# A change to a kernel

A Trainium2 kernel in Tile. Each change is traced through the code before it is run; then its result is given, and at the end why.

## The inputs

From the reference program:

~~~python
D_MODEL = 1024
BATCH = 1
SEQ = 1024
DEPTH = 1
GRID_W = 64
CTX_LEN = 256
N_MOD = 6
FNET_GROUPS = 8
FNET_GROUP_DIM = 64
FNET_WIDTH = FNET_GROUPS * FNET_GROUP_DIM
RET_HEADS = 8
RET_DK = 64
RET_DV = 64
RET_QK_WIDTH = RET_HEADS * RET_DK
RET_V_WIDTH = RET_HEADS * RET_DV
RET_CHUNK = 128
RET_DECAY_BASE = 5.0
IN_WIDTH = FNET_WIDTH + 2 * RET_QK_WIDTH + 2 * RET_V_WIDTH
IN_SPLITS = (FNET_WIDTH, FNET_WIDTH + RET_QK_WIDTH, FNET_WIDTH + 2 * RET_QK_WIDTH,
             FNET_WIDTH + 2 * RET_QK_WIDTH + RET_V_WIDTH)
MIX_WIDTH = FNET_WIDTH + RET_V_WIDTH
ROPE_BASE = 10000.0
N_EXPERTS = 32
TOP_K = 4
D_EXPERT = D_MODEL
SWIGLU_LIMIT = 7.0
SWIGLU_ALPHA = 1.702
MOE_BLOCK = 128
NORM_EPS = 1e-6
kernel_name = "hybrid_fnet_retention_moe_dit"
_first_inputs = setup_inputs
_narrow_inputs = setup_inputs
~~~

## The kernel

This version passes the check below. Parts that the changes do not touch are left out, as marked.

~~~python
from collections import defaultdict, deque
from contextlib import ExitStack
import numpy as np
import concourse.bass as bass
import concourse.tile as tile
from concourse import mybir
F32 = mybir.dt.float32
F32R = mybir.dt.float32r
BF = mybir.dt.bfloat16
I32 = mybir.dt.int32
U32 = mybir.dt.uint32
AF = mybir.ActivationFunctionType
OP = mybir.AluOpType
AX = mybir.AxisListType
PS = bass.MemoryType.PSUM
EPS = 1e-6
D = 1024
NT = 8
NCT = 2
NE = 32
# ... lines 21 to 27 left out
ALPHA = 1.702
NRAW = 5
def whole(r):
    return 2 if CAPS[r] <= 140 else 1
BY_LOAD = [192, 176, 168, 162, 162, 156, 152, 150, 148, 146, 142, 140, 138, 136, 134, 132,
           130, 128, 128, 126, 122, 120, 118, 114, 112, 110, 108, 108, 104, 104, 92, 84]
ORDER = list(range(32))
CAPS = [BY_LOAD[q] for q in ORDER]
CMAX = max(BY_LOAD)
C7 = float(7.0 * ALPHA / (1.0 + np.exp(-7.0 * ALPHA)))
MAXB = 64
LN2 = float(np.log(2.0))
def constants():
# ... lines 41 to 53 left out
    cc, sc = np.cos(a) / 256, np.sin(a) / 256
    c["chan"] = np.stack([np.block([[cc, z], [z, cc]]), np.block([[sc, z], [z, sc]])], axis=1)
    pos = np.arange(1024)
# ... lines 57 to 63 left out
    misc = np.zeros((128, 5, 128))
# ... lines 65 to 70 left out
    cols = np.zeros((128, 8))
# ... lines 72 to 76 left out
    cols[:, 5] = i % 32
    cols[:, 6] = 1024 + i
    cols[:, 7] = i
    caps = np.asarray(CAPS)[i % 32]
# ... lines 81 to 91 stand in the diff
        self.nc, self.tc, self.T = nc, tc, T
        self.dump, self.upto = dump, upto
    def dumpt(self, name, t):
        if self.dump is not None and name in self.dump:
# ... lines 96 to 108 left out
    def build(self):
        nc, tc, T = self.nc, self.tc, self.T
        with ExitStack() as es:
            const = es.enter_context(tc.tile_pool(name="const", bufs=1))
# ... lines 113 to 115 left out
            nc.sync.dma_start(sc[:, :, 1], T["c_ctx"].rearrange("(p k) -> p k", k=8))
            self.sc = sc
            misc = const.tile([128, 5, 128], F32, name="misc")
            nc.scalar.dma_start(misc, T["misc"])
# ... lines 120 to 127 stand in the diff
            self.m5c = const.tile([128, 8], F32, name="m5c")
# ... lines 129 to 147 stand in the diff
        nc, tc, T = self.nc, self.tc, self.T
        ident, cols, misc = self.ident, self.cols, self.misc
        with ExitStack() as es:
            p1 = es.enter_context(tc.tile_pool(name="p1", bufs=1))
            up = es.enter_context(tc.tile_pool(name="up", bufs=1))
            sm = es.enter_context(tc.tile_pool(name="sm", bufs=2))
            pm = es.enter_context(tc.tile_pool(name="pm", bufs=4, space=PS))
            pt = es.enter_context(tc.tile_pool(name="pt", bufs=2, space=PS))
            po = es.enter_context(tc.tile_pool(name="po", bufs=2, space=PS))
            with tc.manual_schedule():
                self.mixing(p1, up, sm, pm, pt, po)
    def mixing(self, p1, up, sm, pm, pt, po):
        nc, T = self.nc, self.T
        ident, cols, misc = self.ident, self.cols, self.misc
        def unit(dt=F32):
            return up.tile([128, 512], dt, name="u", bufs=NU)
# ... lines 164 to 167 left out
        def bank(pool=pm, name="mm"):
            return pool.tile([128, 512], F32, name=name)
# ... lines 170 to 173 left out
        def a4(ap):
            return ap.rearrange("p (a n) -> p a n", a=4)
        def wide(col, n):
            return col.unsqueeze(2).to_broadcast([128, col.shape[1], n])
# ... lines 178 to 184 left out
        slots, fill = defaultdict(list), deque()
        self.tick, self.credit, self.rate = 0, 0.0, 0.0
        def at(n, f):
            slots[self.tick + n].append(f)
# ... lines 189 to 208 left out
        def product(ps, lhs, rhs, late=0):
# ... lines 210 to 233 left out
        def stream(src, use, gate=99):
# ... lines 235 to 254 left out
        def weights(src, gate, scale=None, order=range(8)):
# ... lines 256 to 259 left out
                    def upper():
                        p.append(unit(F32R))
                        if s is None:
                            nc.scalar.activation(p[0], raw, AF.Copy)
                        else:
                            nc.scalar.activation(p[0], raw, AF.Copy, scale=s)
                    def lower():
                        hi, lo = p[0], half()
                        if s is None:
                            nc.vector.tensor_sub(lo, raw, hi)
                        else:
                            nc.vector.scalar_tensor_tensor(lo, raw, s, hi, op0=OP.mult, op1=OP.subtract)
                        got.append((hi, lo))
# ... lines 273 to 281 left out
        nc.scalar.dma_start(lg, bcast(T["ret_decay"], 0, 16))
        rows = p1.tile([68, 128], F32, name="rows")
        for name, r0, n in (("mod_b", 0, 48), ("norm_w", 48, 16), ("ret_norm_w", 64, 4)):
            nc.scalar.dma_start(rows[r0:r0 + n, :], bass.AP(tensor=T[name].tensor, offset=T[name].offset, ap=[[128, n], [1, 128]]))
# ... lines 286 to 291 stand in the diff
        nc.vector.tensor_copy(scr[:, :, 0:2], sc)
        nc.vector.tensor_sub(scr[:, :, 2:4], sc, scr[:, :, 0:2])
        sel = p1.tile([4, 2], F32, name="sel")
        nc.vector.tensor_add(sel, ident[0:4, 0:2], ident[0:4, 2:4])
        ps = bank(pt, "tr")
# ... lines 297 to 302 left out
        xT = [[None, None] for _ in range(8)]
        cT = [None] * 4
        src = {}
        def load(t):
            src[t] = pair()
            row = T["x"][0, t * 128:(t + 1) * 128, :] if t < NT else T["ctx"][0, (t - NT) * 128:(t - NT + 1) * 128, :]
            for hf in range(2):
                nc.sync.dma_start(src[t][hf], row[:, hf * 512:(hf + 1) * 512])
# ... lines 311 to 373 left out
                    stage["ps"] = pm.tile([4, 512], F32, name="mm")
# ... lines 375 to 391 left out
        mcol = po.tile([128, 16, 2], F32, name="po")
# ... lines 393 to 450 left out
        modc = p1.tile([128, 4, 8], F32, name="modc")
# ... lines 452 to 454 left out
                ps = pt.tile([128, 4], F32, name="tr")
# ... lines 456 to 486 left out
        def turn4(x, evac):
            ps = bank(pt, "tr")
            for a in range(4):
                nc.tensor.transpose(ps[:, a * 128:(a + 1) * 128], x[:, a * 128:(a + 1) * 128], ident)
            return evac(ps)
        rope = p1.tile([128, NT, 2, 32], F32, name="rope")
        nc.scalar.dma_start(rope, T["rope"])
        rw = p1.tile([128, 8, NE], F32, name="rw")
        nc.scalar.dma_start(rw, T["router_w"][0].rearrange("(k p) n -> p k n", p=128))
        rb = p1.tile([128, NE], F32, name="rb")
# ... lines 497 to 585 left out
        order = [NT, NT + 1] + list(range(NT))
# ... lines 587 to 702 left out
        for t in range(NT - 1, -1, -1):
# ... lines 704 to 708 left out
            gs[t] = unit()
            nc.scalar.activation(gs[t], ps, AF.Silu)
        begin(wf, 4, 0.2, 40)
# ... lines 712 to 717 stand in the diff
                if q is None or q[2] != 99:
                    break
                fill.remove(q)
                q[1]()
            nc.vector.tensor_mul(modc[:, 2, :], modc[:, 2, :], colv[:, 56:64])
            nc.vector.tensor_copy(self.m5c, modc[:, 3, :])
        def spread(c, hf):
# ... lines 725 to 731 stand in the diff
        for t in (0, 4, 1, 5, 2, 6, 3, 7):
            ps = proj(wf, t)
# ... lines 734 to 767 left out
        for ct in range(4):
            cs = slice(ct * 128, (ct + 1) * 128)
            U, V = unit(), unit()
            for par in range(2):
                ps = bank()
                product(ps, [(eo[k, par][0][:, cs], eo[k, par][1][:, cs]) for k in range(4)], dft[4 * par:4 * par + 4])
                nc.scalar.activation(U[:, par * 256:par * 256 + 256], ps[:, 0:256], AF.Copy)
                nc.vector.tensor_copy(V[:, par * 256:par * 256 + 256], ps[:, 256:512])
# ... lines 776 to 781 stand in the diff
        for ct in range(4):
            nc.vector.tensor_copy(fr[ct][1][:, 0:1], ps[:, ct:ct + 1])
# ... lines 784 to 789 left out
        def norm2(t, x):
            h2 = pair()
            rs = self.rms(sm, x, pair2())
            for hf in range(2):
# ... lines 794 to 810 stand in the diff
        def again(t):
# ... lines 812 to 817 stand in the diff
                again(t + 1)
            c0 = (t % 4) * 128
# ... lines 820 to 822 left out
            for hf in range(2):
# ... lines 824 to 828 left out
                nc.vector.tensor_add(x[hf], x[hf], tmp)
                nc.sync.dma_start(self.acc[t * 128:(t + 1) * 128, hf * 512:(hf + 1) * 512], x[hf])
# ... lines 831 to 971 stand in the diff
        nc.vector.tensor_copy(dst[..., 0], src)
        nc.vector.tensor_sub(r1, src, dst[..., 0])
        nc.vector.tensor_copy(dst[..., 1], r1)
        nc.vector.tensor_sub(dst[..., 2], r1, dst[..., 1])
# ... lines 976 to 993 stand in the diff
            for t in range(NT):
                a = self.ep.tile([128, D], F32, name="rows")
                nc.sync.dma_start(a, self.acc[t * 128:(t + 1) * 128, :])
                o = self.ep.tile([128, D], F32, name="orow", bufs=2)
                ss = self.es_.tile([128, 3], F32, name="ss")
                nc.scalar.activation(o, a, AF.Square, accum_out=ss[:, 0:1])
# ... lines 1000 to 1009 stand in the diff
                return
# ... lines 1011 to 1022 stand in the diff
        def upper(g, a):
            if g < len(G):
                parts[g, a] = self.upper(raw[g, a], G[g][1] < 4)
        def lower(g, a):
            if g < len(G):
# ... lines 1028 to 1063 stand in the diff
                rows[r, b] = self.ep.tile([128, D], F32, name="rows")
                nc.gpsimd.indirect_dma_start(out=rows[r, b][0:m, :], out_offset=None, in_=self.Hd, in_offset=bass.IndirectOffsetOnAxis(ap=idx[0:m, :], axis=0))
        def turn(r):
# ... lines 1067 to 1069 left out
            X[r] = self.ep.tile([128, 8, 2 * n], F32R, name="xT", bufs=1)
# ... lines 1071 to 1082 left out
        def finish(r):
# ... lines 1084 to 1086 left out
            def step(b, m, idx, gate, h):
                if h == 0:
                    out[b] = self.ep.tile([128, D], F32, name="orow", bufs=2)
                ps = self.px.tile([128, 4, 128], F32, name="px")
                for k in range(4):
                    nc.tensor.transpose(ps[0:m, k, :], Y[r][:, 4 * h + k, b * 128:b * 128 + m], self.ident)
                def rest():
                    nc.scalar.activation(out[b][0:m, h * 512:(h + 1) * 512], ps[0:m].rearrange("p a n -> p (a n)"), AF.Copy, scale=gate[0:m, :])
                    if h:
                        nc.gpsimd.indirect_dma_start(out=self.acc, out_offset=bass.IndirectOffsetOnAxis(ap=idx[0:m, :], axis=0), in_=out[b][0:m, :], in_offset=None, compute_op=OP.add)
# ... lines 1097 to 1122 stand in the diff
                af = self.ep.tile([128, 8, n], F32, name="af", bufs=1)
                side = finish(r - 1)
            if c == 4:
                Y[r] = self.ep.tile([128, 8, n], F32, name="yT", bufs=1)
            def second(ps, i, j, ks):
                first, last = 0 in ks, 7 in ks
# ... lines 1129 to 1135 left out
            for a in range(2):
                rest = [side.pop(0)() for _ in range(min(len(side), 2 if c >= 4 else 1))]
                if len(pss) <= a:
                    pss.append(self.ph.tile([128, 2, 512], F32, name="ph"))
# ... lines 1140 to 1146 left out
                        pss.append(self.ph.tile([128, 2, 512], F32, name="ph"))
# ... lines 1148 to 1169 left out
                late = stages[2:]
# ... lines 1171 to 1173 left out
                    for j in (0, 1):
                        second(pss[0], j, j, range(6, 8))
                    side = turn(r + 1)
# ... lines 1177 to 1182 stand in the diff
                sels[r + 4] = select(r + 4)
            if c == 5 and r + 2 < NE:
                gather(r + 2)
# ... lines 1186 to 1195 left out
        ps = self.px.tile([128, 4, 128], F32, name="px")
# ... lines 1197 to 1221 left out
    def yout(self, ps, j0, yT, n, bias, parted=4):
# ... lines 1223 to 1239 left out
    def upper(self, raw, pairs):
        hi = self.wp.tile(list(raw.shape), F32R, name="hi", bufs=5)
        self.nc.scalar.activation(self.views(hi, pairs, True), self.views(raw, pairs, False), AF.Copy)
        return hi
    def lower(self, raw, hi, pairs):
        lo = self.wp.tile(list(raw.shape), BF, name="lo", bufs=4)
        self.nc.vector.tensor_sub(self.views(lo, pairs, True), self.views(raw, pairs, False), self.views(hi, pairs, True))
        return hi, lo
# ... lines 1248 to 1255 left out
        nc, T = self.nc, self.T
        xT, blocks = fetched
        w1 = T["expert_w1"][0][bass.ds(e, 1)].rearrange("a (k p) n -> (a p) k n", p=128)
        w2 = T["expert_w2"][0][bass.ds(e, 1)].rearrange("a (k p) n -> (a p) k n", p=128)
        def load(src, c, pairs):
            out = []
            for a in range(2):
                raw = self.wp.tile([128, 4, 512], F32, name="raw", bufs=NRAW)
                nc.sync.dma_start(raw, src[:, 4 * a:4 * a + 4, c * 512:(c + 1) * 512])
                out.append(self.lower(raw, self.upper(raw, pairs), pairs))
            return out
# ... lines 1267 to 1271 left out
                ps = self.ph.tile([128, 2, 512], F32, name="ph")
# ... lines 1273 to 1280 left out
                ps = self.ph.tile([128, 2, 512], F32, name="ph")
# ... lines 1282 to 1285 left out
        for b, (m, idx, inf) in enumerate(blocks):
            o = self.ep.tile([128, D], F32, name="orow", bufs=2)
            for g in range(2):
                ps = self.px.tile([128, 4, 128], F32, name="px")
# ... lines 1290 to 1294 left out
        nc, cols = self.nc, self.cols
        xT = self.ep.tile([128, 8, 2 * n], F32R, name="xT", bufs=1)
        ip = self.px.tile([128, 8], F32, name="px")
        for t in range(NT):
            nc.tensor.matmul(ip[:, 0:6], sel[:, t, :], aux(t), start=t == 0, stop=t == NT - 1)
        inf = self.es_.tile([128, 8], F32, name="info")
        idx = self.es_.tile([128, 1], I32, name="idxo")
# ... lines 1302 to 1307 left out
        rows = self.ep.tile([128, D], F32, name="rows")
# ... lines 1309 to 1312 left out
    def overflow(self):
        nc, tc, T = self.nc, self.tc, self.T
        cnt = nc.values_load(self.nblk[0:1, 0:1], min_val=0, max_val=MAXB)
        with tc.For_i(0, cnt, 1) as b:
            par = self.es_.tile([128, 4], F32, name="par")
            nc.sync.dma_start(par, self.tab[bass.ds(b, 1), :].to_broadcast([128, 4]))
# ... lines 1319 to 1325 stand in the diff
                nc.vector.tensor_mul(tmp, src, oh[:, None, :].to_broadcast([128, NT, NE]))
                nc.vector.tensor_reduce(pc[:, i, :], tmp, axis=AX.X, op=OP.add)
            nc.vector.tensor_scalar(pc[:, 0, :], pc[:, 0, :], par[:, 1:2], None, op0=OP.subtract)
# ... lines 1329 to 1343 stand in the diff
def kernel(**inputs):
    import concourse.bacc as bacc
# ... lines 1346 to 1348 left out
    T = {n: nc.dram_tensor(f"in_{n}_dram", arrays[f"in_{n}_dram"].shape, F32, kind="ExternalInput").ap() for n in INPUTS}
    for n, a in constants().items():
        arrays[f"const_{n}"] = a
        T[n] = nc.dram_tensor(f"const_{n}", a.shape, F32, kind="ExternalInput").ap()
# ... lines 1353 to 1357 left out
~~~

## The check

Each version is built for the chip and then run in the instruction-level simulator with its race detector on. The run must end, and the outputs must be finite and agree with the reference within bounds. A version can fail by a data race, a semaphore race, a deadlock, NaN or inf, wrong values, a read of memory that it has not written, or a refusal by the build. The simulator fills memory that was never written with NaN and refuses most reads of bytes that still belong to an earlier tile. Tile gives a tile its slot at its first write; tiles of one tag take their slots in the order in which the code first writes them, while other ready work may be reordered; a deadlock over slots is found when the kernel is built.

## Change 1, to the kernel above

~~~diff
--- before.py
+++ after.py
@@ -81,11 +81,7 @@
     cols = np.concatenate([cols, caps[:, None], i[:, None] + 1024, i[:, None] + 1152], axis=1)
     c["cols"] = cols
     c["caps"] = np.tile(np.asarray(CAPS)[None], (128, 1))
-    rows = np.zeros((128, 3, 256))
-    rows[:, 0] = 1 + np.arange(256)[None]
-    rows[:, 1] = np.arange(256)[None] % 32
-    rows[:, 2] = np.tile(ORDER, 8)[None]
-    c["rows"] = rows
+    c["rows"] = np.tile(np.concatenate([np.arange(32), 1 + np.arange(CMAX), np.tile(ORDER, 4)])[None], (128, 1))
     return {k: np.ascontiguousarray(v, dtype=np.float32) for k, v in c.items()}
 class K:
     def __init__(self, nc, tc, T, dump=None, upto=None):
@@ -120,8 +116,9 @@
             cols = const.tile([128, 11], F32, name="cols")
             nc.scalar.dma_start(cols, T["cols"])
             self.misc, self.cols = misc, cols
-            self.iota = const.tile([128, NE], F32, name="iota")
-            nc.scalar.dma_start(self.iota, T["rows"][:, 1, 0:NE])
+            rows = const.tile([128, NE + CMAX + 128], F32, name="rows")
+            nc.scalar.dma_start(rows, T["rows"])
+            self.iota, self.places, self.order = rows[:, 0:NE], rows[:, NE:NE + CMAX], rows[:, NE + CMAX:]
             self.mhalf = const.tile([128, 8], F32, name="mhalf")
             nc.vector.memset(self.mhalf, -0.5)
             self.ident = misc[:, 0, :]
@@ -129,19 +126,16 @@
             self.M = const.tile([128, NT, NE], BF, name="M")
             self.G = const.tile([128, NT, NE], F32, name="G")
             self.Mc = const.tile([128, NT + 1, NE], BF, name="Mc")
+            self.onb = const.tile([128, 128], BF, name="onb")
+            self.tri = const.tile([128, 128], BF, name="tri")
             dram = es.enter_context(tc.tile_pool(name="dram", bufs=1, space=bass.MemoryType.DRAM))
             self.Hd = dram.tile([1280, D], F32, name="Hd")
             self.acc = dram.tile([1280, D], F32, name="acc")
+            self.biasd = dram.tile([128, NE, 24], F32, name="biasd")
             self.tab = dram.tile([128, 4], F32, name="tab")
             self.tabi = dram.tile([128, 1], I32, name="tabi")
             self.mixer()
             if self.upto == "mixer":
-                return
-            self.late = es.enter_context(tc.tile_pool(name="late", bufs=1))
-            self.rowsc = self.late.tile([128, 3, 256], F32, name="rowsc")
-            nc.scalar.dma_start(self.rowsc, T["rows"])
-            self.routing()
-            if self.upto == "routing":
                 return
             self.moe()
     def mixer(self):
@@ -286,6 +280,8 @@
         ones = p1.tile([128, 128], F32, name="ones")
         nc.gpsimd.memset(ones, 1.0)
         nc.gpsimd.memset(self.Mc[:, 0, :], 0.0)
+        nc.gpsimd.memset(self.onb, 1.0)
+        nc.gpsimd.tensor_copy(self.tri, misc[:, 3, :])
         sc = self.sc
         nc.scalar.activation(sc, sc, AF.Silu)
         scr = p1.tile([128, 8, 4], F32R, name="scr")
@@ -712,6 +708,7 @@
         dft = weights(T["dft"], 4)
         eo, zlo = {}, {}
         diag = {}
+        rsum = p1.tile([128, NE], F32, name="rsum")
         def ended():
             while loads or fill:
                 q = waiting()
@@ -725,7 +722,37 @@
             d = diag[c, hf] = unit()
             for q in range(4):
                 nc.vector.tensor_scalar(d[:, q * 128:(q + 1) * 128], ident, modc[:, c, 4 * hf + q:4 * hf + q + 1], None, op0=OP.mult)
+        bx = []
+        def bload():
+            for ap, n in ((T["expert_b1"][0], 4), (T["expert_b2"][0], 2)):
+                for q in range(n):
+                    bx.append(unit())
+                    nc.scalar.dma_start(bx[-1][0:NE, :], ap[:, q * 512:(q + 1) * 512])
+        def biases():
+            ps = [bank(pt, "tr").rearrange("p (j e) -> p j e", e=NE) for _ in range(2)]
+            for j in range(24):
+                if j < 16:
+                    jj = j % 8
+                    u = bx[jj // 2][0:NE, jj % 2 * 256 + j // 8:jj % 2 * 256 + 256:2]
+                else:
+                    u = bx[j // 4][0:NE, j % 4 * 128:j % 4 * 128 + 128]
+                nc.tensor.transpose(ps[j // 16][:, j % 16, :], u, ident[0:NE, 0:NE])
+            for q in range(2):
+                es = slice(16 * q, 16 * q + 16)
+                dst = unit()[:, 0:384].rearrange("p (e j) -> p e j", e=16)
+                dj = dst.rearrange("p e j -> p j e")
+                nc.scalar.activation(dj[:, 0:8, :], ps[0][:, 0:8, es], AF.Copy)
+                nc.vector.tensor_scalar(dj[:, 8:16, :], ps[0][:, 8:16, es], 1.0, None, op0=OP.add)
+                nc.vector.scalar_tensor_tensor(dj[:, 16:24, :], ps[1][:, 0:8, es], ALPHA, self.m5c.unsqueeze(2).to_broadcast([128, 8, 16]), op0=OP.mult, op1=OP.mult)
+                nc.sync.dma_start(self.biasd[:, es, :], dst)
+        def router():
+            u = unit()[:, 0:256].rearrange("p (k e) -> p k e", k=8)
+            nc.vector.tensor_mul(u, rw, wide(modc[:, 1, :], NE))
+            nc.vector.tensor_reduce(rsum, u.rearrange("p k e -> p e k"), axis=AX.X, op=OP.add)
+            nc.vector.tensor_mul(rw, rw, wide(modc[:, 2, :], NE))
+        at(10, bload)
         at(13, ended)
+        at(14, router)
         for c in range(3):
             for hf in range(2):
                 at(18 + 5 * (2 * c + hf), lambda c=c, hf=hf: spread(c, hf))
@@ -776,6 +803,10 @@
             nc.vector.tensor_copy(nyq[:, ct:ct + 1], V[:, 0:1])
             nc.vector.memset(V[:, 0:1], 0.0)
             at(2, lambda ct=ct, U=U, V=V: channels(ct, U, V))
+        biases()
+        ps = bank(po, "po")
+        nc.tensor.matmul(ps[:, 0:NE], ones, rsum, start=True, stop=True)
+        nc.vector.tensor_add(rb, rb, ps[:, 0:NE])
         flush()
         ps = pm.tile([128, 4], F32, name="mm")
         nc.tensor.matmul(ps, chan[:, 0, :], nyq, start=True, stop=True)
@@ -794,17 +825,17 @@
                 nc.vector.scalar_tensor_tensor(h2[hf], x[hf], rs, modr[2][hf], op0=OP.mult, op1=OP.mult)
                 nc.vector.tensor_add(h2[hf], h2[hf], modr[1][hf])
                 nc.sync.dma_start(self.Hd[t * 128:(t + 1) * 128, hf * 512:(hf + 1) * 512], h2[hf])
-            h2T = [None, None]
+            xT = [None, None]
             def turn(g):
                 def evac(ps):
-                    h2T[g] = a4(unit())
-                    nc.scalar.activation(h2T[g], a4(ps), AF.Copy)
-                turn4(h2[g], evac)
+                    xT[g] = a4(unit())
+                    nc.scalar.activation(xT[g], a4(ps), AF.Copy)
+                turn4(x[g], evac)
             def route():
                 lps = bank(po, "po")[:, 0:NE]
                 for k in range(8):
-                    nc.tensor.matmul(lps, h2T[k // 4][:, k % 4, :], rw[:, k, :], start=k == 0, stop=k == 7)
-                self.top4(t, lps, rb, sm)
+                    nc.tensor.matmul(lps, xT[k // 4][:, k % 4, :], rw[:, k, :], start=k == 0, stop=k == 7)
+                self.top4(t, lps, rs, rb, sm)
             for n, f in ((5, lambda: turn(0)), (6, lambda: turn(1)), (8, route)):
                 at(n, f)
         xs = {}
@@ -812,6 +843,11 @@
             xs[t] = pair()
             for hf in range(2):
                 nc.scalar.dma_start(xs[t][hf], T["x"][0, t * 128:(t + 1) * 128, hf * 512:(hf + 1) * 512])
+        z = unit()
+        nc.gpsimd.memset(z, 0.0)
+        for dst in (self.Hd, self.acc):
+            for a in range(4):
+                nc.scalar.dma_start(dst[1024 + a // 2 * 128:1152 + a // 2 * 128, (a % 2) * 512:(a % 2) * 512 + 512], z)
         again(0)
         for t in range(NT):
             if t + 1 < NT:
@@ -831,141 +867,125 @@
             norm2(t, x)
         flush()
         self.dumpt("G", self.G)
-    def top4(self, t, lps, rb, sm):
+    def top4(self, t, lps, rs, rb, sm):
         nc = self.nc
         lo = sm.tile([128, NE], F32, name="lo")
-        nc.vector.tensor_add(lo, lps, rb)
+        nc.vector.scalar_tensor_tensor(lo, lps, rs, rb, op0=OP.mult, op1=OP.add)
         v8 = sm.tile([128, 8], F32, name="v8")
         i8 = sm.tile([128, 8], U32, name="i8")
         nc.vector.max(v8, lo)
         nc.vector.max_index(i8, v8, lo)
         i8f = sm.tile([128, 4], F32, name="i8f")
         nc.vector.tensor_copy(i8f, i8[:, 0:4])
+        oh = sm.tile([128, 4, NE], F32, name="oh")
+        nc.vector.tensor_tensor(oh, self.iota[:, None, :].to_broadcast([128, 4, NE]), i8f.unsqueeze(2).to_broadcast([128, 4, NE]), op=OP.is_equal)
+        mf = sm.tile([128, NE], F32, name="mf")
+        nc.vector.tensor_reduce(mf, oh.rearrange("p k e -> p e k"), axis=AX.X, op=OP.add)
+        nc.vector.tensor_copy(self.M[:, t, :], mf)
+        nc.vector.tensor_add(self.Mc[:, t + 1, :], self.Mc[:, t, :], mf)
         nv = sm.tile([128, 3], F32, name="nv")
         nc.vector.tensor_scalar(nv[:, 0:1], v8[:, 0:1], -1.0, None, op0=OP.mult)
         e4 = sm.tile([128, 4], F32, name="e4")
         nc.scalar.activation(e4, v8[:, 0:4], AF.Exp, bias=nv[:, 0:1], accum_out=nv[:, 1:2])
         nc.vector.reciprocal(nv[:, 2:3], nv[:, 1:2])
         nc.vector.tensor_scalar(e4, e4, nv[:, 2:3], None, op0=OP.mult)
-        oh = sm.tile([128, 4, NE], F32, name="oh")
-        nc.vector.tensor_tensor(oh, self.iota[:, None, :].to_broadcast([128, 4, NE]), i8f.unsqueeze(2).to_broadcast([128, 4, NE]), op=OP.is_equal)
-        mf = sm.tile([128, NE], F32, name="mf")
-        nc.vector.tensor_reduce(mf, oh.rearrange("p k e -> p e k"), axis=AX.X, op=OP.add)
-        nc.vector.tensor_copy(self.M[:, t, :], mf)
         nc.vector.tensor_mul(oh, oh, e4.unsqueeze(2).to_broadcast([128, 4, NE]))
         nc.vector.tensor_reduce(self.G[:, t, :], oh.rearrange("p k e -> p e k"), axis=AX.X, op=OP.add)
-        nc.vector.tensor_add(self.Mc[:, t + 1, :], self.Mc[:, t, :], self.M[:, t, :])
-    def routing(self):
-        nc, tc, T = self.nc, self.tc, self.T
-        const, misc, cols = self.late, self.misc, self.cols
-        ident = self.ident
+    def routing(self, rp):
+        nc, T = self.nc, self.T
+        const, misc, cols, ident = self.late, self.misc, self.cols, self.ident
         self.prk = const.tile([128, NT, NE], F32, name="prk")
         self.grk = const.tile([128, NT, NE], F32, name="grk")
         self.aux = const.tile([128, NT, NE, 6], BF, name="aux")
         self.eid = const.tile([1, NE], I32, name="eid")
-        self.bias = const.tile([128, 24, NE], F32, name="bias")
         self.nblk = const.tile([1, 1], I32, name="nblk")
-        with ExitStack() as es:
-            rp = es.enter_context(tc.tile_pool(name="rp", bufs=1))
-            ps = es.enter_context(tc.tile_pool(name="rps", bufs=4, space=PS))
-            psb = es.enter_context(tc.tile_pool(name="rpb", bufs=1, space=PS))
-            tri = rp.tile([128, 128], BF, name="tri")
-            nc.vector.tensor_copy(tri, misc[:, 3, :])
-            onb = rp.tile([128, 128], BF, name="onb")
-            nc.vector.memset(onb, 1.0)
-            b1 = rp.tile([NE, 2 * D], F32, name="b1")
-            nc.scalar.dma_start(b1, T["expert_b1"][0])
-            b2 = rp.tile([NE, D], F32, name="b2")
-            nc.scalar.dma_start(b2, T["expert_b2"][0])
-            mc4 = rp.tile([128, 4, NE], BF, name="mc4")
-            nc.vector.tensor_copy(mc4, self.Mc[:, NT:NT + 1, :].to_broadcast([128, 4, NE]))
-            cnt = ps.tile([128, 512], F32, name="q")
-            nc.tensor.matmul(cnt[:, 0:NE], onb, self.Mc[:, NT, :], start=True, stop=True)
-            cntc = ps.tile([128, 512], F32, name="q")
-            nc.tensor.matmul(cntc[:, 0:1], mc4.rearrange("p a e -> p (a e)"), onb[:, 0:1], start=True, stop=True)
-            pos = ps.tile([128, 512], F32, name="q")
-            nc.tensor.matmul(pos[:, 0:256], tri, self.M.rearrange("p t e -> p (t e)"), start=True, stop=False)
-            nc.tensor.matmul(pos[:, 0:256], onb, self.Mc[:, 0:NT, :].rearrange("p t e -> p (t e)"), start=False, stop=True)
-            key = rp.tile([128, NE], F32, name="key")
-            nc.vector.scalar_tensor_tensor(key, cnt[:, 0:NE], 32.0, self.rowsc[:, 1, 0:NE], op0=OP.mult, op1=OP.subtract)
-            keyc = rp.tile([128, 3], F32, name="keyc")
-            nc.vector.scalar_tensor_tensor(keyc[:, 0:1], cntc[:, 0:1], 32.0, cols[:, 5:6], op0=OP.mult, op1=OP.subtract)
-            scr = rp.tile([128, NE], F32, name="scr")
-            nc.vector.tensor_scalar(scr, key, keyc[:, 0:1], None, op0=OP.is_gt, op1=OP.add, accum_out=keyc[:, 1:2])
-            R = rp.tile([128, 128], F32, name="R")
-            nc.vector.scalar_tensor_tensor(R, self.rowsc[:, 2, 0:128], keyc[:, 1:2], misc[:, 4, :], op0=OP.is_equal, op1=OP.mult)
-            pm = rp.tile([128, NT, NE], F32, name="pm")
-            nc.vector.scalar_tensor_tensor(pm.rearrange("p t e -> p (t e)"), pos[:, 0:256], 1.0, self.M.rearrange("p t e -> p (t e)"), op0=OP.add, op1=OP.mult)
-            er = ps.tile([128, 512], F32, name="q")
-            nc.tensor.matmul(er[0:1, 0:NE], cols[0:NE, 5:6], R[0:NE, 0:NE], start=True, stop=True)
-            nc.vector.tensor_copy(self.eid, er[0:1, 0:NE])
-            for src, dst in ((pm, self.prk), (self.G, self.grk)):
-                pt = ps.tile([128, 512], F32, name="q")
-                for g in range(2):
-                    nc.tensor.transpose(pt[:, g * 128:(g + 1) * 128], src[:, 4 * g:4 * g + 4, :].rearrange("p t e -> p (t e)"), ident)
-                sT = rp.tile([128, 256], F32, name="sT", bufs=2)
-                nc.scalar.activation(sT, pt[:, 0:256], AF.Copy)
-                pr = ps.tile([128, 512], F32, name="q")
-                for g in range(2):
-                    nc.tensor.matmul(pr[:, g * 128:(g + 1) * 128], sT[:, g * 128:(g + 1) * 128], R, start=g == 0, stop=True, skip_group_check=True)
-                nc.vector.tensor_copy(dst.rearrange("p t e -> p (t e)"), pr[:, 0:256])
-            for t in range(NT):
-                nc.gpsimd.memset(self.aux[:, t, :, 0], 128.0 * t)
-            nc.gpsimd.memset(self.aux[:, :, :, 2], 1.0)
-            nc.gpsimd.tensor_copy(self.aux[:, :, :, 1], cols[:, 7:8].unsqueeze(2).to_broadcast([128, NT, NE]))
-            nc.vector.tensor_scalar(self.grk, self.grk, 1.0 / ALPHA, None, op0=OP.mult)
-            self.parts3(self.aux[:, :, :, 3:6], self.grk, rp)
-            bp = psb.tile([128, 2, 512], F32, name="bp")
-            for j in range(24):
-                if j < 16:
-                    src = b1[:, (j % 8) * 256 + j // 8:(j % 8 + 1) * 256:2]
-                else:
-                    src = b2[:, (j - 16) * 128:(j - 15) * 128]
-                nc.tensor.matmul(bp[:, j // 16, (j % 16) * NE:(j % 16 + 1) * NE], src, R[0:NE, 0:NE], start=j % 16 == 0, stop=True, skip_group_check=True)
-            nc.scalar.activation(self.bias[:, 0:8, :].rearrange("p j r -> p (j r)"), bp[:, 0, 0:256], AF.Copy)
-            nc.vector.tensor_scalar(self.bias[:, 8:16, :].rearrange("p j r -> p (j r)"), bp[:, 0, 256:512], 1.0, None, op0=OP.add)
-            nc.vector.scalar_tensor_tensor(self.bias[:, 16:24, :], bp[:, 1, 0:256].rearrange("p (j r) -> p j r", j=8), ALPHA, self.m5c.unsqueeze(2).to_broadcast([128, 8, NE]), op0=OP.mult, op1=OP.mult)
-            nb = rp.tile([NE, 4], F32, name="nb")
-            er2 = ps.tile([128, 512], F32, name="q")
-            cc = rp.tile([128, 1], F32, name="cc")
-            nc.vector.tensor_copy(cc, cntc[:, 0:1])
-            nc.tensor.matmul(er2[0:NE, 0:1], R[0:NE, 0:NE], cc[0:NE, :], start=True, stop=True)
-            nc.vector.tensor_sub(nb[:, 0:1], er2[0:NE, 0:1], cols[0:NE, 8:9])
-            t128 = rp.tile([NE, 8], F32, name="t128")
-            nc.vector.tensor_scalar(t128, self.rowsc[0:NE, 0, 0:8], 128.0, -128.0, op0=OP.mult, op1=OP.add)
-            nc.vector.tensor_scalar(t128, t128, nb[:, 0:1], None, op0=OP.is_lt, op1=OP.add, accum_out=nb[:, 1:2])
-            tri32 = rp.tile([NE, NE], F32, name="tri32")
-            nc.vector.tensor_add(tri32, misc[0:NE, 3, 0:NE], ident[0:NE, 0:NE])
-            nbw = rp.tile([NE, 128], F32, name="nbw")
-            nc.vector.tensor_copy(nbw, nb[:, 1:2].to_broadcast([NE, 128]))
-            cum = ps.tile([128, 512], F32, name="q")
-            nc.tensor.matmul(cum[:, 0:NE], nbw, tri32, start=True, stop=True)
-            eib = ps.tile([128, 512], F32, name="q")
-            ecol = rp.tile([NE, 128], F32, name="ecol")
-            nc.vector.tensor_copy(ecol, cols[0:NE, 5:6].to_broadcast([NE, 128]))
-            nc.tensor.matmul(eib[:, 0:NE], ecol, R[0:NE, 0:NE], start=True, stop=True)
-            cumi = rp.tile([128, NE + 1], F32, name="cumi")
-            nc.vector.memset(cumi[:, 0:1], 0.0)
-            nc.vector.tensor_copy(cumi[:, 1:], cum[:, 0:NE])
-            nc.vector.tensor_copy(self.nblk, cumi[0:1, NE:NE + 1])
-            tb = rp.tile([128, 4], F32, name="tb")
-            nc.vector.tensor_scalar(scr, cumi[:, 1:], cols[:, 7:8], None, op0=OP.is_le, op1=OP.add, accum_out=tb[:, 0:1])
-            ohr = rp.tile([128, NE], F32, name="ohr")
-            nc.vector.tensor_scalar(ohr, self.rowsc[:, 1, 0:NE], tb[:, 0:1], None, op0=OP.is_equal)
-            bs = rp.tile([128, NE], F32, name="bs")
-            nc.vector.tensor_scalar(bs, cumi[:, 0:NE], cols[:, 7:8], -128.0, op0=OP.subtract, op1=OP.mult)
-            capr = rp.tile([128, NE], F32, name="capr")
-            nc.scalar.dma_start(capr, T["caps"])
-            nc.vector.tensor_add(bs, bs, capr)
-            nc.vector.tensor_mul(bs, bs, ohr)
-            nc.vector.tensor_reduce(tb[:, 1:2], bs, axis=AX.X, op=OP.add)
-            nc.vector.tensor_mul(scr, eib[:, 0:NE], ohr)
-            nc.vector.tensor_reduce(tb[:, 2:3], scr, axis=AX.X, op=OP.add)
-            nc.vector.memset(tb[:, 3:4], 0.0)
-            nc.scalar.dma_start(self.tab, tb)
-            tbi = rp.tile([128, 1], I32, name="tbi")
-            nc.vector.tensor_copy(tbi, tb[:, 2:3])
-            nc.scalar.dma_start(self.tabi, tbi)
+        spare = self.wp.tile([128, 512], F32, name="raw", bufs=NRAW)
+        capr = rp.tile([128, NE], F32, name="capr")
+        nc.gpsimd.dma_start(capr, T["caps"])
+        for t in range(NT):
+            nc.gpsimd.memset(self.aux[:, t, :, 0], 128.0 * t)
+        nc.gpsimd.memset(self.aux[:, :, :, 2], 1.0)
+        nc.gpsimd.tensor_copy(self.aux[:, :, :, 1], cols[:, 7:8].unsqueeze(2).to_broadcast([128, NT, NE]))
+        onb, tri = self.onb, self.tri
+        mc4 = rp.tile([128, 4, NE], BF, name="mc4")
+        nc.vector.tensor_copy(mc4, self.Mc[:, NT:NT + 1, :].to_broadcast([128, 4, NE]))
+        pq = self.ph.tile([128, 2, 512], F32, name="ph")
+        cnt, cntc = pq[:, 0, :], pq[:, 1, :]
+        nc.tensor.matmul(cnt[:, 0:NE], onb, self.Mc[:, NT, :], start=True, stop=True)
+        nc.tensor.matmul(cntc[:, 0:1], mc4.rearrange("p a e -> p (a e)"), onb[:, 0:1], start=True, stop=True)
+        pr = self.ph.tile([128, 2, 512], F32, name="ph")
+        pos = pr[:, 0, :]
+        nc.tensor.matmul(pos[:, 0:256], tri, self.M.rearrange("p t e -> p (t e)"), start=True, stop=False)
+        nc.tensor.matmul(pos[:, 0:256], onb, self.Mc[:, 0:NT, :].rearrange("p t e -> p (t e)"), start=False, stop=True)
+        key = rp.tile([128, NE], F32, name="key")
+        nc.vector.scalar_tensor_tensor(key, cnt[:, 0:NE], 32.0, self.iota, op0=OP.mult, op1=OP.subtract)
+        keyc = rp.tile([128, 3], F32, name="keyc")
+        nc.vector.scalar_tensor_tensor(keyc[:, 0:1], cntc[:, 0:1], 32.0, cols[:, 5:6], op0=OP.mult, op1=OP.subtract)
+        scr = rp.tile([128, NE], F32, name="scr")
+        nc.vector.tensor_scalar(scr, key, keyc[:, 0:1], None, op0=OP.is_gt, op1=OP.add, accum_out=keyc[:, 1:2])
+        R = rp.tile([128, 128], F32, name="R")
+        nc.vector.scalar_tensor_tensor(R, self.order, keyc[:, 1:2], misc[:, 4, :], op0=OP.is_equal, op1=OP.mult)
+        er = pr[:, 1, :]
+        nc.tensor.matmul(er[0:1, 0:NE], cols[0:NE, 5:6], R[0:NE, 0:NE], start=True, stop=True)
+        nc.vector.tensor_copy(self.eid, er[0:1, 0:NE])
+        pm = rp.tile([128, NT, NE], F32, name="pm")
+        nc.vector.scalar_tensor_tensor(pm.rearrange("p t e -> p (t e)"), pos[:, 0:256], 1.0, self.M.rearrange("p t e -> p (t e)"), op0=OP.add, op1=OP.mult)
+        def ranked(src, sT, put):
+            ps = self.ph.tile([128, 2, 512], F32, name="ph")
+            for g in range(2):
+                nc.tensor.transpose(ps[:, 0, g * 128:(g + 1) * 128], src[:, 4 * g:4 * g + 4, :].rearrange("p t e -> p (t e)"), ident)
+            nc.scalar.activation(sT, ps[:, 0, 0:256], AF.Copy)
+            for g in range(2):
+                nc.tensor.matmul(ps[:, 1, g * 128:(g + 1) * 128], sT[:, g * 128:(g + 1) * 128], R, start=g == 0, stop=True, skip_group_check=True)
+            put(ps[:, 1, 0:256].rearrange("p (t e) -> p t e", t=NT))
+        ranked(pm, spare[:, 0:256], lambda ps: nc.vector.tensor_copy(self.prk, ps))
+        yield
+        ranked(self.G, spare[:, 256:512], lambda ps: nc.vector.tensor_scalar(self.grk, ps, 1.0 / ALPHA, None, op0=OP.mult))
+        self.parts3(self.aux[:, :, :, 3:6], self.grk, rp)
+        cc = rp.tile([128, 1], F32, name="cc")
+        nc.vector.tensor_copy(cc, cntc[:, 0:1])
+        yield
+        nb = rp.tile([NE, 4], F32, name="nb")
+        er2 = self.px.tile([128, 4, 128], F32, name="px")
+        nc.tensor.matmul(er2[0:NE, 0, 0:1], R[0:NE, 0:NE], cc[0:NE, :], start=True, stop=True)
+        ecol = rp.tile([NE, 128], F32, name="ecol")
+        nc.vector.tensor_copy(ecol, cols[0:NE, 5:6].to_broadcast([NE, 128]))
+        eib = self.px.tile([128, 4, 128], F32, name="px")
+        nc.tensor.matmul(eib[:, 0, 0:NE], ecol, R[0:NE, 0:NE], start=True, stop=True)
+        nc.vector.tensor_sub(nb[:, 0:1], er2[0:NE, 0, 0:1], cols[0:NE, 8:9])
+        ebr = rp.tile([128, NE], F32, name="ebr")
+        nc.vector.tensor_copy(ebr, eib[:, 0, 0:NE])
+        t128 = rp.tile([NE, 8], F32, name="t128")
+        nc.vector.tensor_scalar(t128, self.places[0:NE, 0:8], 128.0, -128.0, op0=OP.mult, op1=OP.add)
+        nc.vector.tensor_scalar(t128, t128, nb[:, 0:1], None, op0=OP.is_lt, op1=OP.add, accum_out=nb[:, 1:2])
+        tri32 = rp.tile([NE, NE], F32, name="tri32")
+        nc.vector.tensor_add(tri32, misc[0:NE, 3, 0:NE], ident[0:NE, 0:NE])
+        nbw = rp.tile([NE, 128], F32, name="nbw")
+        nc.vector.tensor_copy(nbw, nb[:, 1:2].to_broadcast([NE, 128]))
+        yield
+        cum = self.px.tile([128, 4, 128], F32, name="px")
+        nc.tensor.matmul(cum[:, 0, 0:NE], nbw, tri32, start=True, stop=True)
+        cumi = rp.tile([128, NE + 1], F32, name="cumi")
+        nc.vector.memset(cumi[:, 0:1], 0.0)
+        nc.vector.tensor_copy(cumi[:, 1:], cum[:, 0, 0:NE])
+        nc.vector.tensor_copy(self.nblk, cumi[0:1, NE:NE + 1])
+        tb = rp.tile([128, 4], F32, name="tb")
+        nc.vector.tensor_scalar(scr, cumi[:, 1:], cols[:, 7:8], None, op0=OP.is_le, op1=OP.add, accum_out=tb[:, 0:1])
+        ohr = rp.tile([128, NE], F32, name="ohr")
+        nc.vector.tensor_scalar(ohr, self.iota, tb[:, 0:1], None, op0=OP.is_equal)
+        bs = rp.tile([128, NE], F32, name="bs")
+        nc.vector.tensor_scalar(bs, cumi[:, 0:NE], cols[:, 7:8], -128.0, op0=OP.subtract, op1=OP.mult)
+        nc.vector.tensor_add(bs, bs, capr)
+        nc.vector.tensor_mul(bs, bs, ohr)
+        nc.vector.tensor_reduce(tb[:, 1:2], bs, axis=AX.X, op=OP.add)
+        nc.vector.tensor_mul(scr, ebr, ohr)
+        nc.vector.tensor_reduce(tb[:, 2:3], scr, axis=AX.X, op=OP.add)
+        nc.vector.memset(tb[:, 3:4], 0.0)
+        nc.scalar.dma_start(self.tab, tb)
+        tbi = rp.tile([128, 1], I32, name="tbi")
+        nc.vector.tensor_copy(tbi, tb[:, 2:3])
+        nc.scalar.dma_start(self.tabi, tbi)
+        yield
     def parts3(self, dst, src, pool):
         nc = self.nc
         r1 = pool.tile(list(src.shape), F32, name="r1")
@@ -976,18 +996,15 @@
     def moe(self):
         nc, tc, T = self.nc, self.tc, self.T
         with ExitStack() as es:
+            self.late = es.enter_context(tc.tile_pool(name="late", bufs=1))
             self.wp = es.enter_context(tc.tile_pool(name="wp", bufs=1))
             self.ep = es.enter_context(tc.tile_pool(name="ep", bufs=2))
             self.es_ = es.enter_context(tc.tile_pool(name="esm", bufs=2))
             self.px = es.enter_context(tc.tile_pool(name="px", bufs=2, space=PS))
             self.ph = es.enter_context(tc.tile_pool(name="ph", bufs=3, space=PS))
-            z = self.ep.tile([128, D], F32, name="rows")
-            nc.vector.memset(z, 0.0)
-            for a in range(2):
-                nc.scalar.dma_start(self.Hd[1024 + a * 128:1152 + a * 128, :], z)
-                nc.scalar.dma_start(self.acc[1024 + a * 128:1152 + a * 128, :], z)
+            rp = es.enter_context(tc.tile_pool(name="rp", bufs=1))
             with tc.manual_schedule():
-                self.experts()
+                self.experts(self.routing(rp))
             self.overflow()
             fin = self.wp.tile([128, D], F32, name="lo", bufs=4)
             nc.scalar.dma_start(fin, bass.AP(tensor=T["final_norm_w"].tensor, offset=T["final_norm_w"].offset, ap=[[0, 128], [1, D]]))
@@ -1000,10 +1017,10 @@
                 self.rstd(ss[:, 1:2], ss[:, 0:1], D)
                 nc.vector.scalar_tensor_tensor(o, a, ss[:, 1:2], fin, op0=OP.mult, op1=OP.mult)
                 nc.sync.dma_start(T["out"][0, t * 128:(t + 1) * 128, :], o)
-    def experts(self):
+    def experts(self, routing):
         nc, T = self.nc, self.T
         G = [(r, c) for r in range(NE) for c in range(6)]
-        raw, full, parts, info, X, A, Y, pend = {}, {}, {}, {}, {}, {}, {}, []
+        raw, full, parts, info, B, X, A, Y, pend = {}, {}, {}, {}, {}, {}, {}, {}, []
         reg = {}
         def load(g):
             if g >= len(G):
@@ -1011,12 +1028,15 @@
             r, c = G[g]
             if c == 0:
                 reg[r] = nc.sync.value_load(self.eid[0:1, r:r + 1], min_val=0, max_val=NE - 1)
+                B[r] = self.es_.tile([128, 24], F32, name="bias", bufs=3)
             e = reg[r]
             src = T["expert_w1" if c < 4 else "expert_w2"][0][bass.ds(e, 1)].rearrange("a (k p) n -> (a p) k n", p=128)
             c0, m = (c * 512, 512) if c < 4 else ((c - 4) * 512, 512 - 128 * whole(r))
             for a in range(2):
                 raw[g, a] = self.wp.tile([128, 4, m], F32, name="raw", bufs=NRAW)
                 nc.sync.dma_start(raw[g, a], src[:, 4 * a:4 * a + 4, c0:c0 + m])
+            if c == 0:
+                nc.sync.dma_start(B[r], self.biasd[:, bass.ds(e, 1), :].rearrange("p a j -> p (a j)"))
             if m < 512:
                 full[g] = self.wp.tile([128, 8, 512 - m], F32, name="full", bufs=2)
                 nc.sync.dma_start(full[g], src[:, :, c0 + m:c0 + 512])
@@ -1028,36 +1048,43 @@
                 parts[g, a] = self.lower(raw.pop((g, a)), parts[g, a], G[g][1] < 4)
         def width(r):
             return max(CAPS[r - r % 2:r - r % 2 + 2]) if r > 1 else CAPS[r]
-        def select(r):
+        def select(r, engine=nc.gpsimd, sel=None):
             w = width(r)
-            sel = self.ep.tile([128, NT, CMAX], BF, name="sel", bufs=3)
+            if sel is None:
+                sel = self.ep.tile([128, NT, CMAX], BF, name="sel", bufs=3)
             for t in range(NT):
-                nc.gpsimd.tensor_scalar(sel[:, t, 0:w], self.rowsc[:, 0, 0:w], self.prk[:, t, r:r + 1], None, op0=OP.is_equal)
+                engine.tensor_scalar(sel[:, t, 0:w], self.places[:, 0:w], self.prk[:, t, r:r + 1], None, op0=OP.is_equal)
             return sel
-        def batch(rs, sels):
+        def batch(rs, sels, lo=0, hi=6, inf=None):
             w = width(rs[0])
             ip = self.px.tile([128, 2, 2, 8], F32, name="px")
-            inf = self.es_.tile([128, 2, 2, 8], F32, name="inf", bufs=3)
-            idx = self.es_.tile([128, 2, 2], I32, name="idx", bufs=3)
+            if inf is None:
+                inf = self.es_.tile([128, 2, 2, 8], F32, name="inf", bufs=3)
             k = len(rs)
             first = True
             for b in range((w + 127) // 128):
                 m = min(128, w - 128 * b)
                 for i, r in enumerate(rs):
                     for t in range(NT):
-                        nc.tensor.matmul(ip[0:m, i, b, 0:6], sels[i][:, t, b * 128:b * 128 + m], self.aux[:, t, r, :], start=first, stop=t == NT - 1, skip_group_check=True)
+                        nc.tensor.matmul(ip[0:m, i, b, lo:hi], sels[i][:, t, b * 128:b * 128 + m], self.aux[:, t, r, lo:hi], start=first, stop=t == NT - 1, skip_group_check=True)
                         first = False
+            if not lo:
+                idx = self.es_.tile([128, 2, 2], I32, name="idx", bufs=3)
             for b in range((w + 127) // 128):
                 m = min(128, w - 128 * b)
                 f = inf[0:m, 0:k, b, :]
-                nc.vector.tensor_copy(f[:, :, 0:6], ip[0:m, 0:k, b, 0:6])
-                nc.vector.tensor_scalar(f[:, :, 6], f[:, :, 2], 1.0, self.cols[0:m, 9 + b:10 + b], op0=OP.subtract, op1=OP.mult)
-                nc.vector.tensor_sub(f[:, :, 6], f[:, :, 0], f[:, :, 6])
-                nc.vector.tensor_add(idx[0:m, 0:k, b], f[:, :, 6], f[:, :, 1])
-                nc.vector.tensor_add(f[:, :, 7], f[:, :, 3], f[:, :, 4])
-                nc.vector.tensor_add(f[:, :, 7], f[:, :, 7], f[:, :, 5])
-            for i, r in enumerate(rs):
-                info[r] = [(min(128, CAPS[r] - b * 128), idx[:, i, b:b + 1], inf[:, i, b, 7:8]) for b in range((CAPS[r] + 127) // 128)]
+                nc.vector.tensor_copy(f[:, :, lo:hi], ip[0:m, 0:k, b, lo:hi])
+                if not lo:
+                    nc.vector.tensor_scalar(f[:, :, 6], f[:, :, 2], 1.0, self.cols[0:m, 9 + b:10 + b], op0=OP.subtract, op1=OP.mult)
+                    nc.vector.tensor_sub(f[:, :, 6], f[:, :, 0], f[:, :, 6])
+                    nc.vector.tensor_add(idx[0:m, 0:k, b], f[:, :, 6], f[:, :, 1])
+                if hi > 3:
+                    nc.vector.tensor_add(f[:, :, 7], f[:, :, 3], f[:, :, 4])
+                    nc.vector.tensor_add(f[:, :, 7], f[:, :, 7], f[:, :, 5])
+            if not lo:
+                for i, r in enumerate(rs):
+                    info[r] = [(min(128, CAPS[r] - b * 128), idx[:, i, b:b + 1], inf[:, i, b, 7:8]) for b in range((CAPS[r] + 127) // 128)]
+            return inf
         rows = {}
         def gather(r):
             for b, (m, idx, gate) in enumerate(info[r]):
@@ -1097,26 +1124,32 @@
                 return rest
             return [lambda b=b, m=m, idx=idx, gate=gate, h=h: step(b, m, idx, gate, h) for b, (m, idx, gate) in enumerate(info[r]) for h in range(2)]
         sels = {}
-        for g in range(3):
-            load(g)
-        sels[0] = select(0)
-        batch([0], [sels[0]])
+        sel = self.wp.tile([128, NT, CMAX], BF, name="raw", bufs=NRAW)
+        next(routing)
+        load(0)
+        sels[0] = select(0, nc.vector, sel)
+        inf = batch([0], [sels[0]], 0, 3)
         gather(0)
+        next(routing)
+        batch([0], [sels[0]], 3, 6, inf)
+        load(1)
+        load(2)
+        upper(0, 0)
+        lower(0, 0)
+        upper(0, 1)
         for r in (1, 2, 3):
             sels[r] = select(r)
-        for g, a in ((0, 0), (0, 1), (1, 0)):
-            upper(g, a)
-        lower(0, 0)
-        lower(0, 1)
-        batch([1], [sels[1]])
         for st in turn(0):
             st()()
+        lower(0, 1)
+        upper(1, 0)
+        batch([1], [sels[1]])
         gather(1)
         late = []
         for g, (r, c) in enumerate(G):
             n = CAPS[r]
             nw = whole(r)
-            bias = lambda j, r=r: self.bias[:, j, r:r + 1]
+            bias = lambda j, r=r: B[r][:, j:j + 1]
             load(g + 3)
             if c == 0:
                 A[r] = self.ep.tile([128, 8, 2 * n], F32R, name="act", bufs=1)
@@ -1177,6 +1210,8 @@
                 if c >= 4:
                     todo = self.yout(pss[a], 4 * (c - 4) + 2 * a, Y[r], n, bias, 4 - nw)
                 pend.append(todo)
+            if r == 0 and c in (1, 2):
+                next(routing)
             if c == 2 and r % 2 == 0 and r + 2 < NE:
                 batch([r + 2, r + 3], [sels[r + 2], sels[r + 3]])
             if c == 3 and r + 4 < NE:
@@ -1319,7 +1354,7 @@
             ei = self.es_.tile([1, 1], I32, name="ei")
             nc.sync.dma_start(ei, self.tabi[bass.ds(b, 1), :])
             oh = self.es_.tile([128, NE], F32, name="oh")
-            nc.vector.tensor_scalar(oh, self.rowsc[:, 1, 0:NE], par[:, 0:1], None, op0=OP.is_equal)
+            nc.vector.tensor_scalar(oh, self.iota, par[:, 0:1], None, op0=OP.is_equal)
             tmp = self.es_.tile([128, NT, NE], F32, name="tmp")
             pc = self.es_.tile([128, 2, NT], F32, name="pc")
             for i, src in enumerate((self.prk, self.grk)):
@@ -1329,15 +1364,13 @@
             aux = self.es_.tile([128, NT, 6], BF, name="auxo")
             nc.vector.tensor_copy(aux[:, :, 0:3], self.aux[:, :, 0, 0:3])
             self.parts3(aux[:, :, 3:6], pc[:, 1, :], self.es_)
-            bt = self.wp.tile([128, 24, NE], F32, name="lo", bufs=4)
-            bo = self.es_.tile([128, 24], F32, name="bo")
-            nc.vector.tensor_mul(bt, self.bias, oh[:, None, :].to_broadcast([128, 24, NE]))
-            nc.vector.tensor_reduce(bo, bt, axis=AX.X, op=OP.add)
             sel = self.ep.tile([128, NT, 128], BF, name="sel", bufs=3)
             for t in range(NT):
-                nc.vector.tensor_scalar(sel[:, t, :], self.rowsc[:, 0, 0:128], pc[:, 0, t:t + 1], None, op0=OP.is_equal)
+                nc.vector.tensor_scalar(sel[:, t, :], self.places[:, 0:128], pc[:, 0, t:t + 1], None, op0=OP.is_equal)
             f = self.fetch(128, sel, lambda t: aux[:, t, :])
             e = nc.sync.value_load(ei[0:1, 0:1], min_val=0, max_val=NE - 1)
+            bo = self.es_.tile([128, 24], F32, name="bias", bufs=3)
+            nc.sync.dma_start(bo, self.biasd[:, bass.ds(e, 1), :].rearrange("p a j -> p (a j)"))
             self.expert(128, e, f, lambda j: bo[:, j:j + 1])
 INPUTS = ["x", "c", "ctx", "c_ctx", "mod_w", "mod_b", "norm_w", "w_in", "w_out", "ret_decay", "ret_norm_w",
           "router_w", "router_b", "expert_w1", "expert_b1", "expert_w2", "expert_b2", "final_norm_w"]
~~~

### Trace

1. The hunks, in order.
- `constants`: `rows` becomes [128, 352], with iota 32, places 192 and order 128.
- `build`: const tiles `rows`, `onb`, `tri`; DRAM `biasd` [128, 32, 24]; `late`, `rowsc` and the `routing()` call leave.
- `mixing`: GpSimd fills `onb` and `tri`; `rsum` added.
- `bload`, `biases`, `router`: tag `u`, both `pt` banks, `rw` scaled in place.
- After the `ct` loop: `biases()`, and a `po` matmul into `rb`.
- `norm2`: transposes `x` instead of `h2`, and passes `rs` to `top4`.
- Zeroing of `Hd` and `acc` rows 1024 to 1279 moves into the mixer.
- `top4`: new logit formula, mask before softmax.
- `routing`: a generator with four yields on tags `ph`, `px`, `raw` and pool `rp`.
- `moe`: `late` and `rp` live beside `wp` and `ep`.
- `experts`: `B[r]` (tag `bias`, 3 slots), split `batch`, new prologue.
- `overflow`: `iota`, `places`, and `bo` by DMA.

2. Constants. 32 + 192 + 128 = 352 = `NE + CMAX + 128`. The widest read is `places[:, 0:w]` with w = 192 at r = 0, which ends exactly at the slice end. `order` is `np.tile(ORDER, 4)`, equal to the old `rowsc[:, 2, 0:128]`.

3. Router algebra. `h2 = x*rs*modr[2] + modr[1]`, so the logit is `rs*(x @ (scale*rw)) + shift @ rw + rb`.
- `spread` places `modc[:, c, 4*hf+q]` at feature 512·hf + 128·q + p, and `rw` is loaded as `(k p)`. Both index feature 128k + p.
- Does `router` read `rw` unscaled for the shift? Yes: `tensor_mul(u, rw, ...)` comes before `tensor_mul(rw, rw, ...)`.
- It fires at 14, after `ended` at 13 has finished `modc[:, 2, :]` and written `m5c`.
- `matmul(ps[:, 0:NE], ones, rsum)` sums over partitions and writes the sum to all 128.
- In `top4`, `lps` is the only PSUM tensor input and `rs` is a pointer scalar. The Trainium skill, "PSUM — Partial Sum Buffer", allows VectorE one tensor input from PSUM, which this meets.
The link from `diag[c]` to `modr[c]` lies in omitted lines.

4. Lifetimes in `norm2`. `x` now lives to tick 6 while `h2` ends at its store, so the count of `u` tiles does not grow here. `rs` now lives to tick 8, and `sm` has 2 slots per tag. A deadlock would need `rms` of t+2 issued before `route` of t. The tick count per tile and the body of `rms` are left out.

5. Biases.
- j = 0 reads `bx[0][0:32, 0:256:2]`, j = 11 reads `bx[1][0:32, 257:512:2]` (b1 columns 769 upward, as in the old (11%8)·256 + 1), and j = 15 reads `bx[3][.., 257:512:2]`.
- j = 16 reads `bx[4][.., 0:128]`; j = 23 reads `bx[5][.., 384:512]`, which is b2 columns 896 to 1023.
- Only partitions 0 to 31 are loaded, and only those are read.
- Each transpose turns [32, 128] into [128, 32]. `ps[0]` gets 16 of them (512 columns); `ps[1]` gets 8 and is read only as `ps[1][:, 0:8, es]`.
- ScalarE and VectorE both read bank `ps[0]`. The same skill page counts two engines' reads of one bank as a collision. Both reads are of one pool tile, and Tile serializes same-bank pairs of two engines within a tensor.
- `dst` is 16·24 = 384 columns, all written before the DMA, and q = 0, 1 cover all 32 experts.
- `biasd` is indexed by expert id, and `e` comes from `eid[r]`, replacing the old product with `R`.
The six `bx` units stay live from tick 10 to `biases()`. `NU` is not printed, so the peak cannot be counted.

6. Zeroing. a = 0 to 3 gives rows 1024:1152 and 1152:1280, each with columns 0:512 and 512:1024. That is the old region, stored from a fully set `z`.

7. Tag `ph`, 3 slots.
- Segment 1 takes `pq`, `pr` and the `ranked` tile, which fills all three.
- `pr` is last read by the `eid` copy and by `pm`, both inside segment 1, so the second `ranked` finds a slot.
- `pq` ends at `tensor_copy(cc, cntc[:, 0:1])` before the second yield, so the expert loop starts with nothing held.
- In `ranked`, `start=g == 0` clears bank 1 and g = 1 overwrites disjoint columns. The transposes sit in bank 0.

8. Tag `raw`, 5 slots, in first-write order:
- `spare` takes slot 1, `raw[0,0]` and `raw[0,1]` take 2 and 3, `sel` takes 4, `raw[1,0]` takes 5.
- `raw[1,1]` needs `spare`, which is freed by the matmuls of the second `ranked`.
- `raw[2,0]` needs `sel`, freed by `batch(..., 3, 6, inf)`. Both releases are written before the loads.
- `raw[2,1]` waits on the sync queue for `lower(0, 0)`. That needs only `raw[0,0]` and `upper(0, 0)`, and neither sits behind the waiting DMA.
There is no cycle. `spare` is 2048 B and `sel` 3072 B, under the 8192 B slot. The prologue runs the same three `upper` and two `lower` calls as before.

9. Split batch for r = 0, w = 192, with blocks m = 128 and 64.
- The first call uses `aux[..., 0:3]`, written by GpSimd in segment 1, and `prk`, written before the first yield. It yields columns 0 to 2, column 6 and `idx`.
- `gather(0)` reads `idx` alone.
- The second call follows `parts3`, uses a fresh `ip`, and writes columns 3 to 5 and 7. The gate in column 7 is first read in `finish(0)`.
- The operand `aux[:, t, 0, 3:6]` starts 6 bytes into a bf16 row. The Trainium skill, "SBUF — State Buffer", asks only for element-size alignment, so it is legal.

10. Yields and tag `px`, 2 slots. `next(routing)` runs twice in the prologue and again at (0,1) and (0,2), four calls for four yields, so `tab`, `tabi` and `nblk` are written before `overflow`. At (0,1), `er2` and `eib` take both slots and are emptied into `nb` and `ebr` in that segment. `turn(0)` is complete by then. At (0,2), `cum` is read out before `batch([2, 3])`.

11. Tag `bias`. `B[0]` is loaded in the prologue, `B[1]` at (0,3), and `B[3]` at (2,3), when expert 0 is long finished. Three slots suffice. Tag `sel` now holds only ranks 1 to 3 at the start, and `select(4)` follows `batch([1])`.

12. Space. The mixer phase grows by about 1.9 KiB per partition: 1408 − 128 + 512 + 128 = 1920 B. The expert phase loses 6144 B (`rowsc`, `bias`) and gains 1792 B in const, about 5.2 KiB in `rp` and 288 B of `bias`, roughly +1.2 KiB net. The totals depend on `NU` and on omitted tiles and cannot be formed.

13. Weighing. No printed line gives a certain fault. The open risks lie in omitted code: a slot deadlock on `u` or `rs` first, then an SBUF refusal. The riskiest new access is `ranked` writing into `spare` and `select` into `sel` on the weight tag. It is closed by `batch([0], [sels[0]], 3, 6, inf)` standing before `load(1)` and `load(2)`. The version is expected to pass.

Verdict before the run: it passes the check (chance of passing: 64 in 100).

### Result

The version passed the check.

## Why change 1 passed

A near version deadlocked:

~~~text
DeadlockException: Deadlock detected!
Tile raw_5092 (needed by I-5093, InstDMACopy from kernel.py::1037) is waiting for a slot of tag 'raw' (without tag= or offset=, a tile's tag is its name) of pool 'wp' (bufs=5); all of that tag's slots are held by raw_5033, raw_5083, raw_5085, raw_5088, raw_5090.
If the tiles on a line above must be live at the same time, raise bufs= for their tag or give some of them another tag.
  line 1386, in kernel: with tile.TileContext(nc) as tc:
~~~

From that version to this one:

~~~diff
--- before.py
+++ after.py
@@ -1127,6 +1127,5 @@
         sel = self.wp.tile([128, NT, CMAX], BF, name="raw", bufs=NRAW)
         next(routing)
-        for g in range(3):
-            load(g)
+        load(0)
         sels[0] = select(0, nc.vector, sel)
         inf = batch([0], [sels[0]], 0, 3)
@@ -1134,4 +1133,6 @@
         next(routing)
         batch([0], [sels[0]], 3, 6, inf)
+        load(1)
+        load(2)
         upper(0, 0)
         lower(0, 0)
~~~

The tight place is tag `raw` of pool `wp`: `NRAW = 5` slots, now also lent to `spare` and `sel`. The deciding rule comes from the check's description and the code, not from a skill page: tiles of one tag take slots in the order of their first writes.

Here that order is `spare`, two tiles of `load(0)`, `sel`, then `raw[1, 0]`: five. The second `ranked` and `batch([0], [sels[0]], 3, 6, inf)` release `spare` and `sel`, and both stand before `load(1)` and `load(2)`. The last tile, `raw[2, 1]`, waits only for `lower(0, 0)`.

The near version ran `for g in range(3): load(g)` before `select(0, nc.vector, sel)`. Its message lists five holders: likely `spare` (raw_5033) and the four tiles of `load(0)` and `load(1)` (raw_5083, raw_5085, raw_5088, raw_5090). The waiter raw_5092 is likely `raw[2, 0]`, and `sel` must come after it. Every release is written after `select`: the second `ranked` follows the first `batch`, which reads `sel`, and `lower` follows `select` on VectorE. Under `manual_schedule` these likely cannot move ahead, which closes the cycle.

The original kernel had the same three-load loop. There `select(0)` used its own tag `sel`, so only the sixth load waited, and `lower(0, 0)` could free it.

The trace in hindsight. The forecast was right. Step 8 decided it: its slot order recounts correctly, and step 13 named the order that the near version lacked: the near version has the same `batch` line, but after the loads. Step 12 is false in two numbers: "about 5.2 KiB in `rp`" is 4952 B before padding, and "roughly +1.2 KiB net" is −6144 + 1792 + 4952 + 288 = 888 B, or 696 B once the removed tag `bo` (192 B) is counted. Steps 3, 4, 5 and 12 rested on left-out lines (`modr`, `rms`, `NU`). The pass settles those doubts for the build and the simulator: no deadlock on `u` or `rs`, no refusal for space, outputs within bounds. A chip run: not run.

To carry over. When scratch tiles borrow the tag of a prefetched weight stream, list that tag's first writes in code order against `bufs`. For each write beyond the last slot, check that the release it needs does not depend on a tile of the same tag written later.
